# A change to a kernel

A Trainium2 kernel in raw Bass. Each change is traced through the code before it is run; then its result is given, and at the end why.

## The inputs

From the reference program:

~~~python
D_MODEL = 1024
BATCH = 1
SEQ = 256
DEPTH = 2
CTX_LEN = 256
GRID_W = 64
N_EVEN = (DEPTH + 1) // 2
N_ODD = DEPTH // 2
EPS = 1e-6
MLA_HEADS = 8
QK_NOPE = 64
QK_ROPE = 32
QK_HEAD = QK_NOPE + QK_ROPE
V_HEAD = 64
Q_LORA = 256
KV_LORA = 128
MLA_WIDTH = MLA_HEADS * V_HEAD
ROPE_BASE = 10000.0
ATTN_BLOCK = 128
S5_WIDTH = 512
S5_GROUP = 16
S5_GROUPS = S5_WIDTH // S5_GROUP
S5_STATE = 64
S5_MIN_STEP = 1e-3
S5_MAX_STEP = 1e-1
EVEN_IN = Q_LORA + KV_LORA + QK_ROPE + S5_WIDTH
EVEN_OUT = MLA_WIDTH + S5_WIDTH
HY_WIDTH = D_MODEL
FILT_EMB = 33
FILT_BANDS = (FILT_EMB - 1) // 2
FILT_HIDDEN = 64
SHORT_CONV = 3
HY_MIN_DECAY = -math.log(1e-2) / 1.5
HY_MAX_DECAY = -math.log(1e-2) / 0.3
N_EXPERTS = 64
TOP_K = 6
EXPERT_FF = 256
SHARED_FF = 256
ROUTE_SCALE = 2.5
MOE_BLOCK = 256
kernel_name = 'hybrid_mla_s5_hyena_moe_prefix_dit'
~~~

The reference program's inputs, by name, type and shape:

~~~text
x: float32 [1, 256, 1024]
c: float32 [1, 1024]
ctx: float32 [1, 256, 1024]
c_ctx: float32 [1024]
ada_w: float32 [2, 1024, 6144]
ada_b: float32 [2, 6144]
ev_w_in: float32 [1, 1024, 928]
mla_q_norm: float32 [1, 256]
mla_w_uq: float32 [1, 256, 768]
mla_kv_norm: float32 [1, 128]
mla_w_ukv: float32 [1, 128, 1024]
mla_q_qknorm: float32 [1, 96]
mla_k_qknorm: float32 [1, 96]
s5_lam_re: float32 [1, 2, 32, 64]
s5_lam_im: float32 [1, 2, 32, 64]
s5_log_step: float32 [1, 2, 32]
s5_b_re: float32 [1, 2, 32, 64, 16]
s5_b_im: float32 [1, 2, 32, 64, 16]
s5_c_re: float32 [1, 2, 32, 16, 64]
s5_c_im: float32 [1, 2, 32, 16, 64]
s5_d: float32 [1, 512]
s5_glu_w: float32 [1, 512, 512]
s5_glu_b: float32 [1, 512]
ev_w_out: float32 [1, 1024, 1024]
hy_w_in: float32 [1, 1024, 3072]
hy_conv_w: float32 [1, 3, 3072]
hy_conv_b: float32 [1, 3072]
hy_f_w1: float32 [1, 33, 64]
hy_f_b1: float32 [1, 64]
hy_f_w2: float32 [1, 64, 64]
hy_f_b2: float32 [1, 64]
hy_f_w3: float32 [1, 64, 2048]
hy_f_freq: float32 [1, 64]
hy_bias: float32 [1, 1024]
hy_w_out: float32 [1, 1024, 1024]
moe_router_w: float32 [2, 1024, 64]
moe_router_b: float32 [2, 64]
moe_w_gate: float32 [2, 64, 1024, 256]
moe_w_up: float32 [2, 64, 1024, 256]
moe_w_down: float32 [2, 64, 256, 1024]
moe_sh_gate: float32 [2, 1024, 256]
moe_sh_up: float32 [2, 1024, 256]
moe_sh_down: float32 [2, 256, 1024]
~~~

## The kernel

This version passes the check below. Parts that the changes do not touch are left out, as marked.

~~~python
import math
from contextlib import ExitStack
import numpy as np
import concourse.bass as bass
from concourse import mybir
F32 = mybir.dt.float32
U32 = mybir.dt.uint32
BF16 = mybir.dt.bfloat16
ALU = mybir.AluOpType
ACT = mybir.ActivationFunctionType
AX = mybir.AxisListType
P = 128
D = 1024
KD = D // P
L = 256
EPS = 1e-6
HEADS, NOPE, ROPE, VH = 8, 64, 32, 64
# ... lines 18 to 21 left out
NCH = 2 * L // T5
# ... lines 23 to 28 left out
NE, TOPK, FF = 64, 6, 256
ROUTE_SCALE = 2.5
HYW = 1024
FH, FE = 64, 33
RING, FIRST_SLOT, SHARED = 6, 2, 1
S = 64
NP = NE // 2
# ... lines 36 to 38 left out
SG = 8
# ... lines 40 to 44 left out
WEXP = KD * FF * 2 + (FF // P) * D
# ... lines 46 to 53 left out
    out, at = {}, 0
# ... lines 55 to 65 left out
HCST, NHCST = offsets((("fc", 2 * L), ("fs", 2 * L), ("ic", 2 * L), ("is", 2 * L), ("decay", 2 * HYW), ("zemb", L)))
class Chain:
    def __init__(self, eng, semaphore, sem):
        self.eng, self.own, self.sem, self.n, self.counts = eng, semaphore, sem, 0, {}
    def __call__(self, ins):
        self.n += 1
        ins.then_inc(self.own, 1)
        self.eng.wait_ge(self.own, self.n)
    def then(self, ins, name):
        self.counts[name] = self.counts.get(name, 0) + 1
        ins.then_inc(self.sem(name), 1)
        self.eng.wait_ge(self.sem(name), self.counts[name])
def program(nc, A):
    with ExitStack() as ctx:
        sems = {}
        def sem(name):
            if name not in sems:
                sems[name] = ctx.enter_context(nc.semaphore(name))
            return sems[name]
        NAR = 53120
        ar = ctx.enter_context(nc.sbuf_tensor("arena", [P, NAR], F32))
        ps = ctx.enter_context(nc.psum_tensor("ps", [P, 8, 512], F32))
# ... lines 88 to 96 left out
        def at(a, width, rows=P):
            return ar[0:rows, a:a + width]
        r_cst, r_cols, r_x, r_h = region(NCST), region(NCOLS), region(KD * L), region(2 * KD * L)
        r_mod, r_ones, r_row, r_sc = region(192), region(P), region(1024), region(16)
        r_eps, r_st, r_flag, r_pad = region(1), region(34), region(2), region(3)
        r_free = top[0]
        ident = at(r_cst, P)
        ones = at(r_ones, P)
        def cst(name, rows=P):
            a, w = CST[name]
            return at(r_cst + a, w, rows)
        def col(name, i=0, n=1, rows=P):
            return at(r_cols + COLS[name][0] + i, n, rows)
        def tiles(a, k, n, rows=P):
            return at(a, k * n, rows).rearrange("p (k t) -> p k t", k=k)
        xT = tiles(r_x, KD, L)
        hT = tiles(r_h, KD, 2 * L)
        hX = tiles(r_h, KD, L)
# ... lines 115 to 185 left out
        m1 = r_free
        m2 = m1 + RING * WEXP
# ... lines 188 to 198 left out
        r_mc = m4 + L + 2 * FF + 2 * P
# ... lines 200 to 212 left out
        assert r_tab + 8 * NE + 24 <= NAR
        rtb = m1
# ... lines 215 to 217 left out
        def mcst(name, i=0, n=None):
            a, w = MCST[name]
            return at(r_mc + a + i, w if n is None else n)
# ... lines 221 to 228 left out
            return 16 * (li * len(range(e % RING, NE, RING)) + e // RING + 1)
        def acc(k):
            return ps[:, ACC + k // 2, (k % 2) * L:(k % 2 + 1) * L]
        def overflow(li, eng, body):
            r = eng.value_load(flags[:, li:li + 1], min_val=0, max_val=L)
            for s in range(1, L // S):
                with eng.If(r > s * S):
# ... lines 236 to 265 stand in the diff
        def ada_chunk(pe, i):
            c = (i - FIRST) % GROUP
            if i == FIRST + GROUP:
                pe.wait_ge(sem("modc_ready"), 1)
            for half in range(2):
                pe.wait_ge(sem(f"ada_in{half}"), 16 * (i - FIRST + 1))
                for k in range(4):
                    a = 2 * (GROUP - 1 - c)
                    last = pe.matmul(ps[32 * k:32 * k + 2 * GROUP, 7, :], scz[:, 4 * half + k, a:a + 2 * GROUP], ada_half(i, half)[:, k],
                                     start=c == 0 and half == 0, stop=c == GROUP - 1 and half == 1, skip_group_check=True)
                last.then_inc(sem("ada_used" if half == 0 else "ada_mm"), 1)
# ... lines 277 to 281 left out
        def ada_evict(act, f, ch, n):
            act.wait_ge(sem("ada_mm"), FIRST + GROUP * (n + 1))
            ch.then(f(adline, ps[:, 7, :], ACT.Copy), "adrow_ready")
# ... lines 285 to 304 left out
        def _(sp):
            def load(dst, src, name, n=16):
                sp.dma_start(dst, src).then_inc(sem(name), 16)
            def ada_load(i):
                if i == FIRST:
                    sp.wait_ge(sem("ada_mm"), 1)
                elif i == SECOND:
                    sp.wait_ge(sem("kk_mm"), 2)
                for half in range(2):
                    if i > FIRST:
                        sp.wait_ge(sem("ada_used" if half == 0 else "ada_mm"), i - FIRST if half == 0 else i)
# ... lines 316 to 329 left out
            sp.wait_ge(sem("u_evicted"), 4)
            load(scr["u_scr"].rearrange("(i p) t c -> p i (t c)", p=P), u_sb.rearrange("p i t c -> p i (t c)"), "uscr_out")
            sp.wait_ge(sem("uscr_out"), 16)
            sp.wait_ge(sem("ctab_ready"), 1)
# ... lines 334 to 336 left out
            sp.wait_ge(sem("kk_ready"), 1)
            for q in range(4):
                load(scr["k_scr"].rearrange("r (i q) n -> r i q n", q=4)[:, :, q], kk[32 * q:32 * q + 32].rearrange("p i j c -> p i (j c)"), "kscr_out")
            for i in range(SECOND + 1, FILL_AT):
                ada_load(i)
            sp.wait_ge(sem("kscr_out"), 64)
            sp.wait_ge(sem("bt_turned"), 16)
            for t in range(T5):
                for g2 in range(2):
                    load(toep[t * C5:(t + 1) * C5].rearrange("p (g b) m -> p g b m", b=2)[:, :, g2],
# ... lines 347 to 351 left out
            sp.wait_ge(sem("pv_mm"), HEADS // 2)
            load(w_out, A["ev_w_out"], "wout_in")
            load(glu_w, A["glu_w"], "glu_in")
            ada_load(OUT_AT + 1)
            def first_experts(li, experts):
                for e in experts:
                    load(wring[:, slot_of(e)], A["w_experts"][li, e], f"w_slot{slot_of(e)}")
            def moe_loads(li):
                sp.wait_ge(sem("x_mixed"), KD * (li + 1))
                load(rw, A["router_w"][li], "rw_in")
# ... lines 362 to 369 stand in the diff
                load(wring[:, slot_of(5)], A["w_experts"][li, 5], f"w_slot{slot_of(5)}")
# ... lines 371 to 376 stand in the diff
                    sp.dma_start(wring[:, 0], A["w_experts"][li, i]).then_inc(sem(f"ov_w{li}"), 16)
                overflow(li, sp, more)
            sp.wait_ge(sem("y_mm"), 1)
            first_experts(0, (0, 1, 3))
            sp.wait_ge(sem("ada_mm"), NADC)
# ... lines 382 to 398 stand in the diff
                load(A["out"][:, 4 * q:4 * q + 4], xT[:, 4 * q:4 * q + 4], "out_done")
            sp.wait_ge(sem("out_done"), 32)
        @block.gpsimd
        def _(pool):
            ch = Chain(pool, sem("pool_chain"), sem)
            ch.then(pool.memset(ones, 1.0), "ones_ready")
# ... lines 405 to 413 left out
            def squared(out_a, out_b, a, b):
# ... lines 415 to 428 left out
            a, b, src, n = pair_a, pair_b, tree, 16
            for out in (est[:, 0:8], tree[:, 0:4], est[:, 0:2], st[:, 2:3]):
# ... lines 431 to 437 left out
                src = out
# ... lines 439 to 444 left out
            def moe_pool(li):
# ... lines 446 to 459 left out
                def more(s, i):
                    pool.wait_ge(sem(f"ov_d{li}"), i * OVD + OVD * NE * (s - 1) + OV_INDEX)
                    pool.wait_ge(sem(f"ov_t{li}"), i + NE * (s - 1) + 1)
                    pool.tensor_tensor(ov_pad, ones[:, 0:1], ones[:, 0:1], ALU.add).then_inc(sem(f"ov_t{li}"), 1)
# ... lines 464 to 469 left out
        def _(pe):
            def mm(out, lhsT, rhs, start, stop, skip=False):
                return pe.matmul(out, lhsT, rhs, start=start, stop=stop, skip_group_check=skip)
# ... lines 473 to 476 left out
            def token_norms(first, bank, use):
                for k in range(KD):
                    pe.wait_ge(sem("squared"), first + k + 1)
                    for t in range(2):
                        last = mm(ps[:, bank, t:t + 1], sqX[:, k, t * P:(t + 1) * P], ones[:, 0:1], k == 0 and t == 0, k == KD - 1, skip=True)
                last.then_inc(sem("norm_mm"), 1)
                pe.wait_ge(sem("rr_ready"), use + 1)
                for t in range(2):
                    last = mm(ps[:, bank, L + t * P:L + (t + 1) * P], rr[:, t:t + 1].broadcast_to([P, P]), ident, True, True)
                last.then_inc(sem("norm_mm"), 1)
# ... lines 487 to 503 left out
            def b_piece(n):
                q, r, hb = n // 4, n // 2 % 2, n % 2
# ... lines 506 to 514 left out
            pe.wait_ge(sem("squared"), 2)
# ... lines 516 to 551 left out
            pe.wait_ge(sem("squared"), 3)
# ... lines 553 to 556 left out
            pe.wait_ge(sem("squared"), 4)
            mm(ps[:, 1, :], ones, sql[:, 1], True, True).then_inc(sem("norm_mm"), 1)
# ... lines 559 to 587 left out
            def over_features(o, h, a, n, of_keys):
                q, row = head_tile(h, of_keys)
                rows = slice(32 * q, 32 * q + HEADS)
# ... lines 591 to 670 left out
            def attend(p):
# ... lines 672 to 674 left out
                for k in range(4):
                    for h in (2 * p, 2 * p + 1):
                        rows = slice((h % 2) * VH, (h % 2 + 1) * VH)
                        last = mm(ps[rows, 4, 0:L], vt[:, k, h * VH:(h + 1) * VH], pT[:, h % 2, k], k == 0, k == 3)
                last.then_inc(sem("pv_mm"), 1)
            def s5_outputs(p):
# ... lines 681 to 686 left out
                for d in range(2):
                    j0 = 1 - d
                    for r, tab in ((0, ctr), (1, ctn)):
                        for i in range(4):
                            for g in pair:
                                rows, gp = slice((g % 2) * N5, (g % 2 + 1) * N5), (8 * i + g) // 2
# ... lines 693 to 738 left out
            for j in range(KD):
                for k in range(4, KD):
                    last = mm(ps[:, j // 2, (j % 2) * L:(j % 2 + 1) * L], w_out[:, k, j * P:(j + 1) * P], zT[:, k - 4], False, k == KD - 1, skip=True)
                last.then_inc(sem("mix_mm"), 1)
            def moe_pe(li):
                def turn(out, in_, one, first):
                    return mm(out, in_, one, True, True) if first else pe.transpose(out, in_, one)
                def gate_up_half(n, k0):
                    for k in range(k0, k0 + 4):
                        for g in range(2):
                            rows = slice(g * S, (g + 1) * S)
                            last = mm(ps[rows, GU, :], xgT[:, n % 2, k, rows], gate_up(slot_of(2 * n + g), k), k == 0, k == KD - 1)
                    return last
                def turn_rows(n):
                    pe.wait_ge(sem(f"gath{n % GD}"), 16 * (li * len(range(n % GD, NP, GD)) + n // GD + 1))
                    for k in range(KD):
                        last = turn(ps[:, DN + k // 4, (k % 4) * P:(k % 4 + 1) * P], xg[:, n % GD, k * P:(k + 1) * P], ident, k == 0)
                    last.then_inc(sem("tx_mm"), 1)
                def to_tokens(n, ks):
                    for k in ks:
# ... lines 759 to 765 stand in the diff
                    for t in range(2):
                        last = mm(ps[:, 5, t * NE:(t + 1) * NE], hX[:, k, t * P:(t + 1) * P], rw[:, k], k == 0 and t == 0, k == KD - 1, skip=True)
                last.then_inc(sem("logits"), 1)
                for t in range(2):
                    for c in range(2):
                        for k in range(4):
                            last = pe.transpose(ps[:, 2 * t + c, k * P:(k + 1) * P], hX[:, 4 * c + k, t * P:(t + 1) * P], ident)
                        last.then_inc(sem("hrow_mm"), 1)
                pe.wait_ge(sem("w_shared"), 16 * (li + 1))
                def shared_gate_up(c):
                    for k in range(KD):
                        last = mm(ps[:, 6 + c // 2, (c % 2) * L:(c % 2 + 1) * L], gate_up(SHARED, k)[:, c * P:(c + 1) * P], hX[:, k], k == 0, k == KD - 1)
                    return last
                def find_tokens(q):
                    pe.wait_ge(sem("sel_ready"), li * (NE // SG) + q + 1)
                    for e in range(SG * q, SG * q + SG):
                        rows = slice((e % 2) * S, (e % 2 + 1) * S)
                        for t in range(2):
                            last = mm(ps[rows, 2 if q == 0 else 1, NR * (e // 2):NR * (e // 2 + 1)], selg[:, q % 2, t, e % SG], rparts[:, t, e], t == 0, t == 1, skip=True)
# ... lines 785 to 798 left out
                mm(ps[:, 0, 2 * NE:3 * NE], ones, m1_, False, True).then_inc(sem("pos_mm"), 1)
# ... lines 800 to 810 left out
                for n in range(NP):
# ... lines 812 to 839 left out
                    for c in range(2):
                        for f in range(2):
                            for g in range(2):
                                rows = slice(g * S, (g + 1) * S)
                                last = mm(ps[rows, DN + c, :], hT2[:, f, rows], w_down(slot_of(2 * n + g), f, c), f == 0, f == 1)
                    last.then_inc(sem("dn_mm"), 1)
# ... lines 846 to 848 left out
                def more(s, i):
# ... lines 850 to 856 left out
                    for k in range(KD):
                        last = turn(ps[:, DN + k // 4, (k % 4) * S:(k % 4 + 1) * S], xg[0:S, 0, k * P:(k + 1) * P], ident[0:S, 0:S], k == 0)
# ... lines 859 to 865 left out
                    for f in range(2):
                        last = turn(ps[:, HT, f * S:(f + 1) * S], hh[0:S, f * P:(f + 1) * P], ident[0:S, 0:S], f == 0)
# ... lines 868 to 873 left out
                    pe.wait_ge(ovd, i * OVD + OVD * base + OV_ROWS)
                    for k in range(KD):
                        last = mm(acc(k), yr[0:S, k * P:(k + 1) * P], ov_oh, False, True, skip=True)
                    last.then_inc(ovp, 1)
                overflow(li, pe, more)
            moe_pe(0)
# ... lines 880 to 951 stand in the diff
        def _(act):
            ch = Chain(act, sem("act_chain"), sem)
            def f(out, in_, func, **kw):
                return act.activation(out, in_, func, **kw)
            act.wait_ge(sem("small_in"), 32)
            act.wait_ge(sem("cleared"), 1)
            ch.then(f(scz[:, :, 2 * GROUP - 2:2 * GROUP], col("c", 0, 16).rearrange("p (k m) -> p k m", m=2), ACT.Silu), "sc_ready")
            def rms(bank, n, count, name, rows=P, width=D, out=None):
                act.wait_ge(sem(name), count)
                return f(out if out is not None else stx[:, 0:n], ps[0:rows, bank, 0:n], ACT.Sqrt, scale=1.0 / width, bias=at(r_eps, 1, rows))
            act.wait_ge(sem("x_in"), 16)
            ch.then(f(hT[:, :, L:2 * L], xT, ACT.Square), "squared")
# ... lines 964 to 966 left out
            ch.then(f(hT[:, :, 0:L], cx, ACT.Square), "squared")
            act.wait_ge(sem("args_ready"), 1)
            ch(f(sm(4), sm(1), ACT.Exp))
            ch(f(sm(5), sm(2), ACT.Sin))
            ch.then(f(sm(6), sm(3), ACT.Sin), "s5_step")
# ... lines 972 to 976 left out
            for k in range(KD):
                f(hT[:, k, L:2 * L], hT[:, k, L:2 * L], ACT.Identity, scale=scol(0, 1, k), bias=scol(0, 0, k)).then_inc(sem("h_x"), 1)
# ... lines 979 to 989 left out
            def b_evict(n):
                q, r, hb = n // 4, n // 2 % 2, n % 2
# ... lines 992 to 1005 left out
            def square_head(n):
                if n >= 3:
                    act.wait_ge(sem("rot_mm"), n - 2 if n < 7 else n + 2)
                src = qh[:, 2 * n:2 * n + 2].rearrange("p h t -> p (h t)") if n < 4 else kh[:, n - 4]
# ... lines 1010 to 1019 left out
            def est_evict(b):
                act.wait_ge(sem("head_mm"), est_done(b))
                r, g0 = b % 2, (b // 2) * 8
                src = ps[:, 1 + b % 2, :].rearrange("p (g d c) -> p g d c", d=2, c=NCH)
                dst = est[:, :, r, g0:g0 + 8].rearrange("p s (g d) -> p g d s", d=2)
# ... lines 1025 to 1067 left out
            for b in range(2):
                ins = f(zT.rearrange("p i (c t) -> p t i c", t=T5)[:, 4 * b:4 * b + 4],
# ... lines 1070 to 1074 left out
            def square_as_added(name, count):
                f(at(r_pad + 2, 1), at(r_eps, 1), ACT.Sqrt)
                for k in range(KD):
                    act.wait_ge(sem(name), count + k + 1)
                    f(sqX[:, k], xT[:, k], ACT.Square).then_inc(sem("squared"), 1)
            def shifted(li, use, jsh):
                for k in range(KD):
                    act.wait_ge(sem("hx_scaled"), KD * use + k + 1)
                    f(hX[:, k], hX[:, k], ACT.Identity, bias=scol(li, jsh, k)).then_inc(sem("hx_ready"), 1)
            def moe_act(li):
# ... lines 1085 to 1096 left out
                def turned_rows(n):
                    act.wait_ge(sem("tx_mm"), li * NP + n + 1)
                    f(xgT[:, n % 2, 0:4].rearrange("p k t -> p (k t)"), ps[:, DN, :], ACT.Copy).then_inc(sem("xt_act"), 1)
                turned_rows(0)
                for n in range(NP):
# ... lines 1102 to 1107 left out
                    act.wait_ge(sem("dn_mm"), li * NP + n + 1)
                    f(yb[:, 0, 512:], ps[:, DN + 1, :], ACT.Copy).then_inc(sem("y_act"), 1)
                    act.wait_ge(sem("y_dve"), 2 * (li * NP + n) + 1)
                    f(yb[:, 1], yr, ACT.Copy).then_inc(sem("y_act"), 1)
                def more(s, i):
                    act.wait_ge(sem(f"ov_p{li}"), i * OVP + OVP * NE * (s - 1) + 3)
                    f(sg[0:S], ps[0:S, GU, 0:FF], ACT.Silu).then_inc(sem(f"ov_a{li}"), 1)
                overflow(li, act, more)
            moe_act(0)
# ... lines 1117 to 1148 stand in the diff
            ch = Chain(dve, sem("dve_chain"), sem)
            tt, ts, stt = dve.tensor_tensor, dve.tensor_scalar, dve.scalar_tensor_tensor
            M, AD, SU = ALU.mult, ALU.add, ALU.subtract
            ch(dve.memset(at(r_eps, 1), EPS))
            ch.then(dve.memset(at(rz, KD * (4 * GROUP - 2)), 0.0), "cleared")
            ch(dve.memset(bdr.rearrange("p t m -> p (t m)"), 0.0))
            ch(dve.memset(bdi.rearrange("p t m -> p (t m)"), 0.0))
            dve.memset(ps[:, 4:8:3, :], 0.0).then_inc(sem("cleared"), 1)
            dve.wait_ge(sem("small_in"), 32)
            dve.tensor_reduce(cst("fold"), ident.rearrange("p (g m) -> p m g", m=32)[:, 0:2 * GROUP], AX.X, ALU.add).then_inc(sem("cleared"), 1)
            dve.wait_ge(sem("s5_step"), 1)
            def cmul(o, a, b, t):
                ch(tt(t, a[1], b[1], M))
                ch(tt(o[0], a[0], b[0], M))
                ch(tt(o[0], o[0], t, SU))
# ... lines 1164 to 1166 left out
            def reduced(out, x, t, quarter):
                ch(ts(t, x, 1.0 / TWO_PI, 0.25 * quarter, M, AD))
                ch(ts(t, t, ROUND, None, AD))
                ch(ts(t, t, ROUND, None, SU))
# ... lines 1171 to 1208 left out
            def normed(li, use, bank, jsh):
# ... lines 1210 to 1212 left out
                for k in range(KD):
                    stt(hX[:, k], xT[:, k], scol(li, jsh + 1, k), ps[:, bank, L:2 * L], M, M).then_inc(sem("hx_scaled"), 1)
            for k in range(KD):
                ts(hT[:, k, 0:L], hT[:, k, 0:L], scol(0, 1, k, 1), scol(0, 0, k, 1), M, AD).then_inc(sem("h_ctx"), 1)
# ... lines 1217 to 1228 left out
            for g2 in range(2):
                rows = slice(g2 * N5, (g2 + 1) * N5)
                ch(dve.tensor_copy(bdr[rows, :, g2 * C5:(g2 + 1) * C5], fb[rows, 0]))
                ch(dve.tensor_copy(bdi[rows, :, g2 * C5:(g2 + 1) * C5], fb[rows, 1]))
            def b_tables(q):
                if q >= 2:
                    dve.wait_ge(sem("bt_turned"), 4 * (q - 1))
                for d in range(2):
# ... lines 1237 to 1249 left out
                    ins = tt(o[1], o[1], bt_tmp, AD)
# ... lines 1251 to 1254 left out
            def chunk_table(i):
# ... lines 1256 to 1274 left out
                else:
                    ins = stt(q.rearrange("p g j c -> p g (j c)"), q.rearrange("p g j c -> p g (j c)"), -1.0,
# ... lines 1277 to 1297 left out
            for half in range(2):
                dve.wait_ge(sem("kk_mm"), half + 1)
                src = ps[:, (0, 3)[half], :].rearrange("p (i d j c) -> p i d j c", d=2, j=T5, c=C5)
# ... lines 1301 to 1359 left out
            for j in range(KD):
                dve.wait_ge(sem("mix_mm"), j // 2 * 2 + 2)
                stt(xT[:, j], ps[:, j // 2, (j % 2) * L:(j % 2 + 1) * L], scol(0, 2, j), xT[:, j], M, AD).then_inc(sem("x_mixed"), 1)
            def moe_dve(li):
# ... lines 1364 to 1407 left out
                def one_hots(b, e):
                    for t in range(2):
                        ins = tt(selg[:, b, t], mcst("iota").unsqueeze(1).broadcast_to([P, SG, S]),
                                 pos[:, t, e:e + SG].unsqueeze(2).broadcast_to([P, SG, S]), ALU.is_equal)
                    ins.then_inc(sem("sel_ready"), 1)
# ... lines 1413 to 1442 left out
                def rest_of_rows(n):
                    dve.wait_ge(sem("y_act"), 2 * (li * NP + n) + 2)
                    tt(yb[:, 2], yr, yb[:, 1], SU).then_inc(sem("y_dve"), 1)
                for n in range(NP):
# ... lines 1447 to 1450 left out
                    ts(oh[:, n % 2], mcst("iota", 0, L), tokf[:, n:n + 1], None, ALU.is_equal).then_inc(sem("oh_ready"), 1)
# ... lines 1452 to 1456 left out
                    stt(hh, sg, wtab[:, n:n + 1], ps[:, GU, FF:2 * FF], M, M).then_inc(sem("h_done"), 1)
                    dve.wait_ge(sem("ht_mm"), li * NP + n + 1)
                    if n >= 1:
                        dve.wait_ge(sem("dn_mm"), li * NP + n)
                    dve.tensor_copy(hT2.rearrange("p f t -> p (f t)"), ps[:, HT, 0:2 * P]).then_inc(sem("hT_ready"), 1)
                    dve.wait_ge(sem("dn_mm"), li * NP + n + 1)
# ... lines 1463 to 1466 left out
                    tt(yr, ps[:, DN:DN + 2, :].rearrange("p b n -> p (b n)"), yb[:, 0], SU).then_inc(sem("y_dve"), 1)
                rest_of_rows(NP - 1)
                dve.wait_ge(sem("sc_mm"), (li + 1) * NP)
                def more(s, i):
                    ovd, ovp = sem(f"ov_d{li}"), sem(f"ov_p{li}")
                    base, own = NE * (s - 1), [0]
                    def oc(ins):
                        own[0] += 1
                        ins.then_inc(ovd, 1)
# ... lines 1476 to 1491 left out
                    oc(stt(hh[0:S], sg[0:S], ov[:, 0:1], ps[0:S, GU, FF:2 * FF], M, M))
# ... lines 1493 to 1498 left out
                for j in range(KD):
                    stt(xT[:, j], acc(j), scol(li, 5, j), xT[:, j], M, AD).then_inc(sem("moe_x"), 1)
            moe_dve(0)
            normed(1, 1, 0, 0)
            def filter_argument(i):
                dve.wait_ge(sem("filter_mm"), i + 1)
                if i == 1:
                    dve.wait_ge(sem("hid_ready"), 1)
                a, t = at(hsc + L, L, FH), at(hsc + 2 * L, L, FH)
                ch(ts(a, ps[0:FH, 4 + i, 0:L], col("fb1" if i == 0 else "fb2", rows=FH), col("freq", rows=FH), AD, M))
                reduced(at(hsc, L, FH), a, t, 0)
                ch.then(ts(t, t, 0.0, None, M), "hid_arg")
            def filter_decay(t):
                for j in range(4):
                    dve.wait_ge(sem("filter_mm"), 2 + 4 * t + j + 1)
# ... lines 1514 to 1556 stand in the diff
            moe_dve(1)
def tiles_of(w):
    k, n = w.shape
    return np.ascontiguousarray(w.reshape(k // P, P, n).transpose(1, 0, 2))
def columns(v):
    return v.reshape(-1, P).T
def constants():
# ... lines 1564 to 1567 left out
    put("ident", np.eye(P, dtype=np.float32))
# ... lines 1569 to 1572 left out
    cos, sin = np.ones((QKH, L), np.float32), np.zeros((QKH, L), np.float32)
# ... lines 1574 to 1585 left out
def hyena_constants():
# ... lines 1587 to 1592 left out
    C, S = np.cos(w).astype(np.float32), np.sin(w).astype(np.float32)
    put("fc", tiles_of(C))
    put("fs", tiles_of(S))
    put("ic", tiles_of(np.ascontiguousarray(C.T) / np.float32(L)))
    put("is", tiles_of(np.ascontiguousarray(S.T) / np.float32(L)))
    t = np.linspace(0.0, 1.0, L, dtype=np.float32)[:, None]
    deltas = np.linspace(-math.log(1e-2) / 1.5, -math.log(1e-2) / 0.3, HYW, dtype=np.float32)
    put("decay", tiles_of(np.exp(-t * deltas).astype(np.float32)))
# ... lines 1601 to 1616 left out
    def put(name, v, rows=P):
# ... lines 1618 to 1666 left out
def kernel(**inputs):
# ... lines 1668 to 1671 left out
    A = {k[3:]: nc.dram_tensor(k, v.shape, mybir.dt.from_np(v.dtype), kind="ExternalInput").ap() for k, v in arrays.items()}
    A["out"] = nc.dram_tensor("out_x", (P, KD, L), F32, kind="ExternalOutput").ap()
# ... lines 1674 to 1677 left out
~~~

## The check

Each version is built for the chip and then run in the instruction-level simulator with its race detector on. The run must end, and the outputs must be finite and agree with the reference within bounds. A version can fail by a data race, a semaphore race, a deadlock, NaN or inf, wrong values, a read of memory that it has not written, or a refusal by the build. The simulator fills memory that was never written with NaN and refuses most reads of bytes that still belong to an earlier tile.

## Change 1, to the kernel above

~~~diff
--- before.py
+++ after.py
@@ -236,30 +236,34 @@
                     with eng.Fori(0, NE) as i:
                         body(s, i)
                 eng.nop()
-        hyw = at(m1, 3 * 4096).rearrange("p (b k n) -> p b k n", b=3, k=KD)
+        h2 = m1 + 2 * WEXP
+        h3 = m1 + 3 * WEXP
+        hyw = at(m1 + WEXP, 3 * 4096).rearrange("p (b k n) -> p b k n", b=3, k=KD)
         hyo = tiles(m1, KD, D)
-        hc0 = m1 + 3 * 4096
-        xc = tiles(hc0 + NHCST, 24, L)
-        ff0 = hc0 + NHCST + 24 * L
-        pp = at(ff0, 2 * 4 * L).rearrange("p (b i t) -> p b i t", b=2, i=4)
-        zt = tiles(ff0 + 2048, KD, L)
-        zs = tiles(ff0 + 4096, 2, HYW)
-        hf = tiles(ff0 + 6144, 4, HYW)
-        HR, HS = tiles(ff0 + 10240, 2, HYW), tiles(ff0 + 12288, 2, HYW)
-        hsq = tiles(ff0 + 10240, 4, HYW)
-        f_w3 = at(ff0 + 14336, 2048, FH)
-        f_w1 = at(ff0 + 16384, FH, FE)
-        f_w2 = at(ff0 + 16384 + FH, FH, FH)
-        hid = tiles(ff0 + 16512, 2, L, FH)
-        hsc = ff0 + 17024
-        hns = at(hsc + 1024, 8)
-        YR, YS = tiles(ff0 + 6144, 2, HYW), tiles(ff0 + 8192, 2, HYW)
-        ytmp = tiles(ff0 + 4096, 2, HYW)
-        assert hsc + 1040 <= NAR, hsc
+        zt = tiles(m1 + 8192, KD, L)
+        x0 = tiles(m1 + 10240, KD, L)
+        xvs = tiles(h3, 2 * KD, L)
+        pp = at(h3 + 4096, 2 * 4 * L).rearrange("p (b i t) -> p b i t", b=2, i=4)
+        zs = tiles(h3 + 6144, 2, HYW)
+        hf = tiles(h3 + 8192, 4, HYW)
+        HR, HS = tiles(h3 + 12288, 2, HYW), tiles(h3 + 14336, 2, HYW)
+        YR, YS = tiles(m2, 2, HYW), tiles(m2 + 2048, 2, HYW)
+        hsq = tiles(m2, 4, HYW)
+        ytmp = tiles(h3 + 8192, 2, HYW // 2)
+        f_w3 = at(m1 + 2048, 2048, FH)
+        f_w1 = at(m1 + 4096, FH, FE)
+        f_w2 = at(m1 + 4096 + FH, FH, FH)
+        hid = tiles(m1 + 4096 + 2 * FH, 2, L, FH)
+        hsc = m1 + 4096 + 2 * FH + 2 * L
+        hns = at(m2 + 5120, 8)
+        HC = {"fc": h3 + 16384, "fs": h3 + 16896, "zemb": h3 + 17408, "ic": m2 + 4096, "is": m2 + 4608, "decay": m1}
+        assert h3 + 17408 + L <= m2 and hsc + 4 * L <= m1 + WEXP and m2 + 5128 <= r_mc
         def hcst(name, k=2, rows=P):
-            a, w = HCST[name]
-            v = at(hc0 + a, w, rows)
+            v = at(HC[name], HCST[name][1], rows)
             return v if k == 1 else v.rearrange("p (k t) -> p k t", k=k)
+        HYP = (2, 4, 3, 5, 0, 1)
+        def short(c):
+            return x0[:, c] if c < KD else xvs[:, c - KD]
         def scol(li, j, k, m=0):
             return mod[:, li, j, k, m:m + 1]
         score_bank = (0, 1, 5)
@@ -362,8 +366,6 @@
                 load(at(rtb, NE), A["router_b"][li:li + 1].broadcast_to([P, NE]), "rw_in")
                 load(at(r_mc, NMCST), A["mcst"], "rw_in")
                 load(wring[:, SHARED], A["w_shared"][li], "w_shared")
-                if li == 1:
-                    first_experts(li, range(4))
                 sp.wait_ge(sem("idx_ready"), 2 * li + 2)
                 load(wring[:, slot_of(4)], A["w_experts"][li, 4], f"w_slot{slot_of(4)}")
                 sp.wait_ge(sem("sh_down"), li + 1)
@@ -371,6 +373,10 @@
                 for e in range(RING, NE):
                     sp.wait_ge(sem("dn_mm"), li * NP + (e - RING) // 2 + 1)
                     load(wring[:, slot_of(e)], A["w_experts"][li, e], f"w_slot{slot_of(e)}")
+                if li == 0:
+                    for n in range(3):
+                        sp.wait_ge(sem("dn_mm"), min(NP - 2 + n, NP - 1))
+                        load(hyw[:, n], A["hy_w_in"][HYP[n]], f"hyw_in{n}")
                 sp.wait_ge(sem("dn_mm"), (li + 1) * NP)
                 def more(s, i):
                     sp.wait_ge(sem(f"ov_d{li}"), i * OVD + OVD * NE * (s - 1) + 1)
@@ -382,17 +388,21 @@
             first_experts(0, (2,))
             moe_loads(0)
             sp.wait_ge(sem("moe_x"), KD)
-            for i in range(6):
-                if i >= 3:
-                    sp.wait_ge(sem("hy_proj"), i - 2)
-                load(hyw[:, i % 3], A["hy_w_in"][i], f"hyw_in{i % 3}")
-                if i == 0:
-                    load(at(hc0, NHCST), A["hcst"], "fw_in")
-                    load(f_w1, A["f_w1"], "fw_in")
-                    load(f_w2, A["f_w2"], "fw_in")
-                    load(f_w3, A["f_w3"], "fw_in")
-            sp.wait_ge(sem("hy_proj"), 6)
+            load(at(HC["fc"], 4 * L), A["hcst"][:, 0:4 * L], "fw_in")
+            load(at(HC["zemb"], L), A["hcst"][:, HCST["zemb"][0]:HCST["zemb"][0] + L], "fw_in")
+            load(f_w1, A["f_w1"], "fw_in")
+            load(f_w2, A["f_w2"], "fw_in")
+            load(f_w3, A["f_w3"], "fw_in")
+            load(at(HC["decay"], 2 * HYW), A["hcst"][:, HCST["decay"][0]:HCST["decay"][0] + 2 * HYW], "fw_in")
+            load(at(HC["ic"], 4 * L), A["hcst"][:, 4 * L:8 * L], "fw_in")
+            for n in range(3, 6):
+                sp.wait_ge(sem("hy_proj"), n - 2)
+                load(hyw[:, n % 3], A["hy_w_in"][HYP[n]], f"hyw_in{n % 3}")
+            sp.wait_ge(sem("hy_proj"), 4)
+            sp.wait_ge(sem("hf_ready"), 8)
             load(hyo, A["hy_w_out"], "hyo_in")
+            sp.wait_ge(sem("Y_ready"), 2)
+            first_experts(1, range(4))
             moe_loads(1)
             for q in range(2):
                 sp.wait_ge(sem("moe_x"), KD + 4 * (q + 1))
@@ -759,7 +769,7 @@
                         for s in range(3):
                             last = mm(acc(k), yb[:, s, k * P:(k + 1) * P], oh[:, n % 2], False, n == NP - 1 and s == 2, skip=True)
                     return last
-                token_norms((4, 21)[li], (4, 0)[li], 2 * li)
+                token_norms((4, 22)[li], (4, 0)[li], 2 * li)
                 pe.wait_ge(sem("rw_in"), 48 * (li + 1))
                 for k in range(KD):
                     pe.wait_ge(sem("hx_ready"), 2 * KD * li + k + 1)
@@ -880,72 +890,88 @@
             def filter_rows(t):
                 for j in range(4):
                     mm(ps[:, 4 + j, :], hid[:, 1, t * P:(t + 1) * P], f_w3[:, j * 512:(j + 1) * 512], True, True).then_inc(sem("filter_mm"), 1)
+            def project(n):
+                pe.wait_ge(sem(f"hyw_in{n % 3}"), 16 * (n // 3 + 1))
+                if n >= 2:
+                    pe.wait_ge(sem("hyp_evicted"), n - 1)
+                for m in range(4 * KD):
+                    j, k = (m % 4, m // 4) if n == 0 else (m // KD, m % KD)
+                    if n == 0 and j == 0:
+                        pe.wait_ge(sem("hx_ready"), KD + k + 1)
+                    last = mm(ps[:, 2 * (1 - n % 2) + j // 2, (j % 2) * L:(j % 2 + 1) * L], hyw[:, n % 3, k, j * P:(j + 1) * P], hX[:, k], k == 0 and j % 2 == 0, k == KD - 1, skip=True)
+                last.then_inc(sem("hy_proj"), 1)
+            def filter_spectrum():
+                for w, (mat, src) in enumerate((("fc", hf), ("fs", zs))):
+                    for m in range(2):
+                        for c in range(2):
+                            n = w * 4 + m * 2 + c
+                            if n >= 4:
+                                pe.wait_ge(sem("H_evicted"), n - 3)
+                            for k in range(2):
+                                last = mm(ps[:, 4 + n % 4, :], hcst(mat)[:, k, m * P:(m + 1) * P], src[:, k, c * 512:(c + 1) * 512], k == 0, k == 1)
+                            last.then_inc(sem("filter_mm"), 1)
+            def spectrum(c):
+                for w, mat in enumerate(("fc", "fs")):
+                    for m in range(2):
+                        for k in range(2):
+                            last = mm(ps[:, 4 + 2 * w + m, :], hcst(mat)[:, k, m * P:(m + 1) * P], zs[:, k, c * 512:(c + 1) * 512], k == 0, k == 1)
+                    last.then_inc(sem("Z_mm"), 1)
+            def convolve(c):
+                for j in range(4):
+                    for w, (mat, src) in enumerate((("ic", YR), ("is", YS))):
+                        for k in range(2):
+                            last = mm(ps[:, 2 * (1 - c) + j // 2, (j % 2) * L:(j % 2 + 1) * L], src[:, k, (4 * c + j) * P:(4 * c + j + 1) * P], hcst(mat)[:, k],
+                                      w == 0 and k == 0, w == 1 and k == 1)
+                    last.then_inc(sem("conv_mm"), 1)
             token_norms(12, 0, 1)
-            for i in range(6):
-                pe.wait_ge(sem(f"hyw_in{i % 3}"), 16 * (i // 3 + 1))
-                if i >= 2:
-                    pe.wait_ge(sem("hyp_evicted"), i - 1)
-                for n in range(4 * KD):
-                    j, k = (n % 4, n // 4) if i == 0 else (n // KD, n % KD)
-                    if i == 0 and j == 0:
-                        pe.wait_ge(sem("hx_ready"), KD + k + 1)
-                    last = mm(ps[:, 2 * (1 - i % 2) + j // 2, (j % 2) * L:(j % 2 + 1) * L], hyw[:, i % 3, k, j * P:(j + 1) * P], hX[:, k], k == 0 and j % 2 == 0, k == KD - 1, skip=True)
-                last.then_inc(sem("hy_proj"), 1)
-                if i == 0:
-                    pe.wait_ge(sem("fw_in"), 64)
-                    mm(ps[0:FH, 4, 0:L], f_w1, hcst("zemb", 1, FE), True, True).then_inc(sem("filter_mm"), 1)
-                if i == 1:
-                    pe.wait_ge(sem("hid_ready"), 1)
-                    mm(ps[0:FH, 5, 0:L], f_w2, hid[:, 0], True, True).then_inc(sem("filter_mm"), 1)
-                if i == 2:
-                    pe.wait_ge(sem("hid_ready"), 2)
-                    filter_rows(0)
-                if i == 3:
-                    pe.wait_ge(sem("hf_ready"), 4)
-                    filter_rows(1)
-                if i == 4:
-                    pe.wait_ge(sem("squared"), 21)
-                    for j in range(8):
-                        for k in range(4):
-                            last = mm(ps[:, 4, j:j + 1], hsq[:, k, j * P:(j + 1) * P], ones[:, 0:1], k == 0, k == 3)
-                    last.then_inc(sem("filter_mm"), 1)
-            pe.wait_ge(sem("hf_comb"), 1)
-            pe.wait_ge(sem("hn_read"), 1)
-            for w, (mat, src) in enumerate((("fc", 0), ("fs", 2))):
-                for m in range(2):
-                    for c in range(2):
-                        n = w * 4 + m * 2 + c
-                        if n >= 4:
-                            pe.wait_ge(sem("H_evicted"), n - 3)
-                        for k in range(2):
-                            last = mm(ps[:, 4 + n % 4, :], hcst(mat)[:, k, m * P:(m + 1) * P], hf[:, src + k, c * 512:(c + 1) * 512], k == 0, k == 1)
-                        last.then_inc(sem("filter_mm"), 1)
+            project(0)
+            pe.wait_ge(sem("fw_in"), 16 * 7)
+            mm(ps[0:FH, 4, 0:L], f_w1, hcst("zemb", 1, FE), True, True).then_inc(sem("filter_mm"), 1)
+            project(1)
+            pe.wait_ge(sem("hid_ready"), 1)
+            mm(ps[0:FH, 5, 0:L], f_w2, hid[:, 0], True, True).then_inc(sem("filter_mm"), 1)
+            project(2)
+            pe.wait_ge(sem("hid_ready"), 2)
+            filter_rows(0)
+            project(3)
+            pe.wait_ge(sem("hf_ready"), 4)
+            filter_rows(1)
+            project(4)
+            pe.wait_ge(sem("hf_sums"), 1)
+            filter_spectrum()
+            pe.wait_ge(sem("z_conv"), 1)
+            pe.wait_ge(sem("hyp_evicted"), 5)
+            for hb in range(2):
+                for t in range(2):
+                    for j in range(4):
+                        last = pe.transpose(ps[:, 2 * (1 - hb) + t, j * P:(j + 1) * P], zt[:, hb * 4 + j, t * P:(t + 1) * P], ident)
+                    last.then_inc(sem("zs_mm"), 1)
             pe.wait_ge(sem("H_evicted"), 8)
-            pe.wait_ge(sem("z_conv"), 1)
-            for t in range(2):
-                for hb in range(2):
-                    for j in range(4):
-                        last = pe.transpose(ps[:, 4 + 2 * t + hb, j * P:(j + 1) * P], zt[:, hb * 4 + j, t * P:(t + 1) * P], ident)
-                    last.then_inc(sem("zs_mm"), 1)
+            pe.wait_ge(sem("zs_ready"), 2)
+            spectrum(0)
             pe.wait_ge(sem("zs_ready"), 4)
-            for w, mat in enumerate(("fc", "fs")):
-                for m in range(2):
-                    for c in range(2):
-                        n = w * 4 + m * 2 + c
-                        for k in range(2):
-                            last = mm(ps[:, n, :], hcst(mat)[:, k, m * P:(m + 1) * P], zs[:, k, c * 512:(c + 1) * 512], k == 0, k == 1)
-                        last.then_inc(sem("Z_mm"), 1)
+            project(5)
+            pe.wait_ge(sem("hf_sums"), 2)
+            for j in range(KD):
+                last = mm(ps[:, 3, j:j + 1], hf[:, 2, j * P:(j + 1) * P], ones[:, 0:1], True, True)
+            last.then_inc(sem("filter_mm"), 1)
             pe.wait_ge(sem("Y_ready"), 1)
+            spectrum(1)
+            pe.wait_ge(sem("yh_terms"), KD + 1)
+            convolve(0)
+            pe.wait_ge(sem("hyp_evicted"), 6)
+            pe.wait_ge(sem("Y_ready"), 2)
+            convolve(1)
+            pe.wait_ge(sem("hyo_in"), 16)
+            for k in range(4):
+                pe.wait_ge(sem("yh_ready"), k + 1)
+                for j in range(KD):
+                    mm(ps[:, 4 + j // 2, (j % 2) * L:(j % 2 + 1) * L], hyo[:, k, j * P:(j + 1) * P], zt[:, k], j % 2 == 0 and k == 0, False, skip=True)
             for j in range(KD):
-                for w, (mat, src) in enumerate((("ic", YR), ("is", YS))):
-                    for k in range(2):
-                        last = mm(ps[:, j // 2, (j % 2) * L:(j % 2 + 1) * L], src[:, k, j * P:(j + 1) * P], hcst(mat)[:, k], w == 0 and k == 0, w == 1 and k == 1)
-                last.then_inc(sem("conv_mm"), 1)
-            pe.wait_ge(sem("yh_ready"), 8)
-            pe.wait_ge(sem("hyo_in"), 16)
-            for j in range(KD):
-                for k in range(KD):
-                    last = mm(ps[:, 4 + j // 2, (j % 2) * L:(j % 2 + 1) * L], hyo[:, k, j * P:(j + 1) * P], zt[:, k], k == 0, k == KD - 1)
+                for k in range(4, KD):
+                    if j == 0:
+                        pe.wait_ge(sem("yh_ready"), k + 1)
+                    last = mm(ps[:, 4 + j // 2, (j % 2) * L:(j % 2 + 1) * L], hyo[:, k, j * P:(j + 1) * P], zt[:, k], False, k == KD - 1, skip=True)
                 last.then_inc(sem("mix_mm"), 1)
             moe_pe(1)
         @block.scalar
@@ -1117,32 +1143,36 @@
             square_as_added("moe_x", 0)
             ch.then(rms(0, 2, 6, "norm_mm", out=at(r_st, 2)), "rms_ready")
             shifted(1, 1, 0)
-            for i in range(6):
-                act.wait_ge(sem("hy_proj"), i + 1)
-                if i >= 2:
-                    act.wait_ge(sem("conv_done"), i - 1)
+            for n in range(6):
+                act.wait_ge(sem("hy_proj"), n + 1)
+                if n >= 2:
+                    act.wait_ge(sem("conv_done"), n - 1)
                 for hb in range(2):
-                    ins = f(pp[:, i % 2, 2 * hb:2 * hb + 2].rearrange("p i t -> p (i t)"), ps[:, 2 * (1 - i % 2) + hb, :], ACT.Copy)
+                    ins = f(pp[:, n % 2, 2 * hb:2 * hb + 2].rearrange("p i t -> p (i t)"), ps[:, 2 * (1 - n % 2) + hb, :], ACT.Copy)
                     if hb == 0:
                         ch(ins)
                     else:
                         ch.then(ins, "hyp_evicted")
-                if i < 2:
-                    act.wait_ge(sem("hid_arg"), i + 1)
-                    ch.then(f(hid[:, i], at(hsc, L, FH), ACT.Sin), "hid_ready")
-                if i == 3:
-                    act.wait_ge(sem("hf_ready"), 8)
-                    ch.then(f(hsq, hf, ACT.Square), "squared")
-                if i == 4:
-                    act.wait_ge(sem("filter_mm"), 10 + 1)
-                    ch.then(f(hns, ps[:, 4, 0:8], ACT.Sqrt, bias=at(r_eps, 1)), "hn_read")
-            for n in range(8):
-                act.wait_ge(sem("filter_mm"), 11 + n + 1)
-                dst = (HR if n < 4 else HS)[:, n // 2 % 2, (n % 2) * 512:(n % 2 + 1) * 512]
-                ch.then(f(dst, ps[:, 4 + n % 4, :], ACT.Copy), "H_evicted")
-            for n in range(4):
-                act.wait_ge(sem("zs_mm"), n + 1)
-                ch.then(f(zs[:, n // 2, (n % 2) * 512:(n % 2 + 1) * 512], ps[:, 4 + n, :], ACT.Copy), "zs_ready")
+                if n < 2:
+                    act.wait_ge(sem("hid_arg"), n + 1)
+                    ch.then(f(hid[:, n], at(hsc, L, FH), ACT.Sin), "hid_ready")
+                elif n < 4:
+                    act.wait_ge(sem("hf_ready"), 4 * (n - 1))
+                    ch.then(f(hsq[:, n - 2::2], hf[:, n - 2::2], ACT.Square), "squared")
+                elif n == 4:
+                    for m in range(8):
+                        act.wait_ge(sem("filter_mm"), 10 + m + 1)
+                        dst = (HR if m < 4 else HS)[:, m // 2 % 2, (m % 2) * 512:(m % 2 + 1) * 512]
+                        ch.then(f(dst, ps[:, 4 + m % 4, :], ACT.Copy), "H_evicted")
+                    for m in range(4):
+                        act.wait_ge(sem("zs_mm"), m + 1)
+                        hb, t = m // 2, m % 2
+                        ch.then(f(zs[:, t, hb * 512:(hb + 1) * 512], ps[:, 2 * (1 - hb) + t, :], ACT.Copy), "zs_ready")
+                    for j in range(KD):
+                        ch.then(f(zt[:, j], zt[:, j], ACT.Identity, scale=col("hybias", j)), "yh_terms")
+                else:
+                    act.wait_ge(sem("filter_mm"), 18 + 1)
+                    ch.then(f(hns, ps[:, 3, 0:8], ACT.Sqrt, bias=at(r_eps, 1)), "yh_terms")
             moe_act(1)
         @block.vector
         def _(dve):
@@ -1514,43 +1544,47 @@
                     ch.then(tt(hf[:, 2 * (j // 2) + t, (j % 2) * 512:(j % 2 + 1) * 512], ps[:, 4 + j, :],
                                hcst("decay")[:, t, (j % 2) * 512:(j % 2 + 1) * 512], M), "hf_ready")
             def filter_directions():
-                dve.wait_ge(sem("squared"), 21)
-                dve.wait_ge(sem("filter_mm"), 10 + 1)
+                dve.wait_ge(sem("squared"), 22)
                 ch(tt(zs, hf[:, 0:2], hf[:, 2:4], SU))
-                ch(tt(hf[:, 0:2], hf[:, 0:2], hf[:, 2:4], AD))
-                ch.then(dve.tensor_copy(hf[:, 2:4], zs), "hf_comb")
-            for i in range(6):
-                dve.wait_ge(sem("hyp_evicted"), i + 1)
+                ch.then(tt(hf[:, 0:2], hf[:, 0:2], hf[:, 2:4], AD), "hf_sums")
+                ch(tt(hsq[:, 0:2], hsq[:, 0:2], hsq[:, 2:4], AD))
+                ch.then(tt(hf[:, 2], hsq[:, 0], hsq[:, 1], AD), "hf_sums")
+            def filtered(c):
+                half = slice(c * 512, (c + 1) * 512)
+                ZR, ZS = ps[:, 4:6, :], ps[:, 6:8, :]
+                dve.wait_ge(sem("Z_mm"), 2 * c + 1)
+                dve.wait_ge(sem("H_evicted"), 8)
+                ch(tt(YR[:, :, half], ZR, HR[:, :, half], M))
+                dve.wait_ge(sem("Z_mm"), 2 * c + 2)
+                ch(tt(ytmp, ZS, HS[:, :, half], M))
+                ch(tt(YR[:, :, half], YR[:, :, half], ytmp, SU))
+                ch(tt(YS[:, :, half], ZR, HS[:, :, half], M))
+                ch(tt(ytmp, ZS, HR[:, :, half], M))
+                ch.then(tt(YS[:, :, half], YS[:, :, half], ytmp, AD), "Y_ready")
+            for n in range(6):
+                dve.wait_ge(sem("hyp_evicted"), n + 1)
                 for j in range(4):
-                    c = 4 * i + j
-                    p_in, o = pp[:, i % 2, j], xc[:, c]
+                    c = 4 * HYP[n] + j
+                    p_in, o = pp[:, n % 2, j], short(c)
                     ch(ts(o, p_in, col("convw", 24 + c), col("convb", c), M, AD))
                     ch(stt(o[:, 1:L], p_in[:, 0:L - 1], col("convw", c), o[:, 1:L], M, AD))
                     ins = stt(o[:, 0:L - 1], p_in[:, 1:L], col("convw", 48 + c), o[:, 0:L - 1], M, AD)
                     ch(ins) if j < 3 else ch.then(ins, "conv_done")
-                if i < 2:
-                    filter_argument(i)
-                elif i < 4:
-                    filter_decay(i - 2)
-                elif i == 4:
+                if n < 2:
+                    filter_argument(n)
+                elif n < 4:
+                    filter_decay(n - 2)
+                else:
+                    filtered(n - 4)
+                if n == 3:
+                    ch.then(tt(zt, xvs[:, 0:KD], xvs[:, KD:], M), "z_conv")
                     filter_directions()
-            dve.wait_ge(sem("hn_read"), 1)
+            dve.wait_ge(sem("yh_terms"), KD + 1)
             ch(dve.reciprocal(hns, hns))
-            ch.then(tt(zt, xc[:, 8:16], xc[:, 16:24], M), "z_conv")
-            dve.wait_ge(sem("Z_mm"), 8)
-            ZR = ps[:, 0:4, :].rearrange("p (m c) n -> p m (c n)", m=2)
-            ZS = ps[:, 4:8, :].rearrange("p (m c) n -> p m (c n)", m=2)
-            ch(tt(YR, ZR, HR, M))
-            ch(tt(ytmp, ZS, HS, M))
-            ch(tt(YR, YR, ytmp, SU))
-            ch(tt(YS, ZR, HS, M))
-            ch(tt(ytmp, ZS, HR, M))
-            ch.then(tt(YS, YS, ytmp, AD), "Y_ready")
             for j in range(KD):
                 dve.wait_ge(sem("conv_mm"), j // 2 * 2 + 2)
-                ch(ts(zt[:, j], zt[:, j], col("hybias", j), None, M))
-                ch(stt(zt[:, j], ps[:, j // 2, (j % 2) * L:(j % 2 + 1) * L], hns[:, j:j + 1], zt[:, j], M, AD))
-                ch.then(tt(zt[:, j], zt[:, j], xc[:, j], M), "yh_ready")
+                ch(stt(zt[:, j], ps[:, 2 * (1 - j // 4) + j % 4 // 2, (j % 2) * L:(j % 2 + 1) * L], hns[:, j:j + 1], zt[:, j], M, AD))
+                ch.then(tt(zt[:, j], zt[:, j], x0[:, j], M), "yh_ready")
             for j in range(KD):
                 dve.wait_ge(sem("mix_mm"), 8 + j // 2 * 2 + 2)
                 stt(xT[:, j], ps[:, 4 + j // 2, (j % 2) * L:(j % 2 + 1) * L], scol(1, 2, j), xT[:, j], M, AD).then_inc(sem("x_mixed"), 1)
~~~

### Trace

1. The diff in order.
 - Layout: `hyw` moves to `m1 + WEXP`. `zt`, `x0`, `xvs`, `pp`, `zs`, `hf`, `HR`, `HS`, `YR`, `YS`, `hsq`, `ytmp`, the filter weights, `hns` and the `HC` constants get new addresses. `HYP` and `short` are new.
 - SP, MoE: `first_experts(1, range(4))` leaves `moe_loads`; three `hyw` loads enter at the tail of layer 0.
 - SP, hyena: seven `fw_in` loads, `hyw` loads 3 to 5, `hyo` behind `hy_proj` 4 and `hf_ready` 8, experts behind `Y_ready` 2.
 - PE: `token_norms` base 21 becomes 22; projections, filter spectrum, transposes, half-width spectra, convolutions and output product are reordered over banks 0 to 7.
 - ACT: split `hsq`, then `H_evicted`, `zs_ready`, `yh_terms`.
 - DVE: `hf_sums`, `filtered(c)`, new bank indices in the last loop.

2. Map, in words from m1. WEXP = 8*256*2 + 2*1024 = 6144, so slots start at 0, 6144, 12288, 18432, 24576 and 30720, and m2 = 36864. `hyw` blocks: 6144-10240, 10240-14336, 14336-18432. `hyo` 0-8192, `zt` 8192-10240, `x0` 10240-12288. From h3 = 18432: `xvs` to 22528, `pp` to 24576, `zs` to 26624, `hf` to 30720, `HR` to 32768, `HS` to 34816, fc/fs to 35840, zemb to 36096. In slot 0: decay 0-2048, `f_w3` to 4096, `f_w1`/`f_w2` to 4224, `hid` to 4736, `hsc` to 5760. At m2: `YR`, `YS` (also `hsq`) to 4096, ic/is to 5120, `hns` to 5128. The new assert covers the ends; the value of `r_mc` is left out.

3. Do the early `hyw` loads hit live expert weights? The body of `slot_of` is left out; FIRST_SLOT = 2, SHARED = 1, and expert 5 waiting on `sh_down` fit (e+2)%6. Slot 1 is last used by e=59 (pair 29), slot 2 by e=60 (pair 30). `min(NP - 2 + n, NP - 1)` gives 30, 31, 31. Block 0 lies in slot 1 and needs 30; blocks 1 and 2 touch slot 2 and need 31. The overflow loads write `wring[:, 0]`, 0-6144, below all three. Each load has its wait.

4. Reloads: n=3,4,5 wait `hy_proj` 1,2,3, and PE waits `16 * (n // 3 + 1)`, so each semaphore has one DMA in flight. The Trainium skill warns about two DMAs sharing a semaphore; `fw_in` has seven, but PE waits only for the full 112 = 16*7.

5. Do the `hcst` slices match their destinations? fc,fs occupy columns 0 to 4L, ic,is 4L to 8L, and decay and zemb are taken by their offsets. The on-chip pairs are adjacent. These loads follow `moe_x` 8, behind overflow and the acc reads, so slot 0 and the m2 scratch are past their layer-0 consumers.

6. Aliases inside `hyw`. `zt` lies in block 0; `z_conv` follows `hyp_evicted` 4, so `project(3)` is finished. `x0` lies in block 1; its first write is at n=4 behind `hyp_evicted` 5, after `project(4)`. `hyo` covers 0-8192: `hy_proj` 4 frees block 0, while `hf_ready` 8 means both `filter_rows` and the decay reads are over, hence also `hid`, `hsc` and `f_w3`. It stops exactly at `zt`.

7. Does the channel order hold? HYP = (2,4,3,5,0,1) gives c = 8-11, 16-19, 12-15, 20-23, 0-3, 4-7. After n=3 all 16 rows of `xvs` exist, and `xvs[:, 0:KD]` times `xvs[:, KD:]` is the old 8:16 times 16:24.

8. Filter sums. `filter_decay(0)` writes hf rows 0 and 2; ACT at n=2 waits `hf_ready` 4 and squares `0::2`. At n=3 it waits 8 and squares `1::2`. `squared`: 4+8+8 = 20, then 21 and 22; DVE waits 22 and the next norms start at 22. `filter_directions` puts the difference in `zs`, the sum in `hf[:, 0:2]`, and the four squared rows in `hf[:, 2]`. ACT has finished reading `hf` by then.

9. `filter_mm`: 1, 2, rows to 10, spectrum 11 to 18, norm 19. ACT waits `10 + m + 1` = 11..18, then 19. PE reuses bank 4+n%4 after `H_evicted` n-3.

10. Does ACT overwrite `zs` while the sine spectrum reads it? ACT passes `filter_mm` 18 before its first `zs` copy. Transposes go to banks 2,3 (hb 0) and 0,1 (hb 1), behind `hyp_evicted` 5. `spectrum(0)` reads columns 0-511, written by the m=0,1 copies, and waits `zs_ready` 2. `project(5)` writes banks 0,1 after `zs_ready` 4.

11. ACT scales `zt` in place after `zs_mm` 4, so the transposes have read it. The norm goes to bank 3, whose transposed data ACT read earlier; `convolve(0)` reuses bank 3 only behind `yh_terms` 9, which includes the `hns` read. No PSUM collision is left there.

12. `filtered(0)`: `Z_mm` 1 opens banks 4,5, `Z_mm` 2 opens 6,7. `ytmp` covers `hf` row 0 only, read for the last time before `H_evicted` 8; row 2 begins 2048 words in and survives for the norm. `YR` overwrites `hsq`, whose DVE reads are chained. `spectrum(1)` rewrites banks 4-7 behind `Y_ready` 1. `filtered(1)` writes columns 512-1023 while `convolve(0)` reads 0-511.

13. Cycle test. ACT at n=4 needs `conv_done` 3 and `hy_proj` 5; PE filter spectrum needs `hf_sums` 1, from DVE n=3, which needs `squared` 22 from ACT n=3. PE then needs `z_conv` and `hyp_evicted` 5, both supplied earlier. ACT at n=5 needs `hy_proj` 6 and `conv_done` 4. DVE n=5 needs `hyp_evicted` 6 and `Z_mm` 4; `spectrum(1)` needs only `Y_ready` 1. No circle forms.

14. Last loop: j=0..3 read banks 2,2,3,3 and j=4..7 banks 0,0,1,1, matching `convolve`, with `conv_mm` 2,2,4,4,6,6,8,8. In the output product, `start` is set only for even j at k=0. By the Trainium skill's PSUM page this clears the whole bank's bits, so odd j at k=0 overwrites and later k add. Even j's own start comes first, so no partial sum is lost. Banks 4-7 are free by `Y_ready` 2.

15. Early experts fill slots 2-5, 12288-36864. At `Y_ready` 2, `project(5)`, the `hf[:, 2]` norm, both spectra, the `pp` convolutions and `HR`/`HS` reads are finished, since PE matmuls complete in order and DVE is chained. `x0` ends at 12288; `YR`, ic and `hns` lie at m2 or above. The shared slot waits for `x_mixed` 16.

16. The riskiest new access is that early expert load over the hyena working set, closed by `sp.wait_ge(sem("Y_ready"), 2)`. The remaining doubt is in the left-out scratch layout. The forecast is a pass.

Verdict before the run: it passes the check (chance of passing: 85 in 100).

### Result

The version passed the check. It also gave the right result on a Trainium2 chip.

## Why change 1 passed

A near version failed with a data race:

~~~text
RaceCondition: Single-core race (core 0)
READ(arena) without proper synchronization with prior op WRITE(arena) which is DVE instruction #695, but this READ is only synchronized with DVE instructions through #680.
Prior Instruction I-11737 : DVE TensorTensor wait:S[dve_chain]>=342 out=[dt.float32@arena_set+45535:[[53120, 128], [1024, 2], [1, 512]]] in=[dt.float32@arena_set+45535:[[53120, 128], [1024, 2], [1, 512]], dt.float32@arena_set+35295:[[53120, 128], [1, 1024]]] op=AluOpType.subtract  update:S[dve_chain]++1
[cut]
~~~

From that version to this one:

~~~diff
--- before.py
+++ after.py
@@ -954,5 +954,5 @@
             pe.wait_ge(sem("hf_sums"), 2)
             for j in range(KD):
-                last = mm(ps[:, 3, j:j + 1], hsq[:, 0, j * P:(j + 1) * P], ones[:, 0:1], True, True)
+                last = mm(ps[:, 3, j:j + 1], hf[:, 2, j * P:(j + 1) * P], ones[:, 0:1], True, True)
             last.then_inc(sem("filter_mm"), 1)
             pe.wait_ge(sem("Y_ready"), 1)
@@ -1549,5 +1549,5 @@
                 ch.then(tt(hf[:, 0:2], hf[:, 0:2], hf[:, 2:4], AD), "hf_sums")
                 ch(tt(hsq[:, 0:2], hsq[:, 0:2], hsq[:, 2:4], AD))
-                ch.then(tt(hsq[:, 0], hsq[:, 0], hsq[:, 1], AD), "hf_sums")
+                ch.then(tt(hf[:, 2], hsq[:, 0], hsq[:, 1], AD), "hf_sums")
             def filtered(c):
                 half = slice(c * 512, (c + 1) * 512)
~~~

The easiest place to break is the filter's sum of squares. It crosses from DVE to PE, and PE reads it late. `spectrum(0)` and `project(5)` come first on PE, and `spectrum(0)` already supplies the `Z_mm` 1 and 2 that let `filtered(0)` write `YR`: the first product needs 1, the subtract needs 2. `YR` and `hsq` both start at `m2`, and the norm's wait on `hf_sums` 2 does not hold back that later write.

The near version left the sum in `hsq[:, 0]`. Its message names a DVE subtract whose output is at 45535, with a second input at 35295. The 10240 words between them equal m2 - (h3 + 8192), so the write is `tt(YR[:, :, half], YR[:, :, half], ytmp, SU)`. The reader is cut. It is likely the PE norm matmul, the only read that differs.

Here DVE writes `hf[:, 2]` and PE reads it. That row starts 2048 words into `hf`, while `ytmp` covers only the first 1024. The old readers of row 2 are done: ACT's squares by `squared` 22, and DVE's by its chain. The next writer is an expert load behind `Y_ready` 2. That needs `Z_mm` 4 from matmuls issued after the norm, and the Trainium skill's TensorE page says matmuls complete in program order. The deciding rule, from the message, is that a read and a write of the same bytes must be ordered. The aliasing comes from the code.

The trace in hindsight. Step 12 decided it: `ytmp` takes row 0 of `hf` and "row 2 begins 2048 words in and survives for the norm". It noted that `YR` overwrites `hsq`, but not that PE reading the sum from `hsq` would race. Step 16 ranked the expert load as riskiest, whereas the near run points to the norm row.

Step 13 is false in "needs only `Y_ready` 1": in PE's order `spectrum(1)` also stands behind `hf_sums` 2 and the `hyw_in2` wait of `project(5)`. Both come without a cycle, so the conclusion holds.

Step 3 inferred the body of `slot_of`; step 2 left `r_mc` open and step 16 the left-out scratch layout, on which step 5's claim about the layer-0 scratch rests. The pass shows no fault there in the simulator, and the chip's result was right as well.

To carry over. When a reordered kernel overlays a buffer on one that another engine still reads late, check that the next writer of those bytes waits for the read itself, not just that the reader waits for the data.
